# A change to a kernel

A Trainium2 kernel in raw Bass. Each change is traced through the code before it is run; then its result is given, and at the end why.

## The inputs

From the reference program:

~~~python
D_MODEL = 1024
BATCH = 1
SEQ = 512
DEPTH = 1
GLA_HEADS = 4
GLA_DK = 128
GLA_DV = 256
GLA_GATE_RANK = 16
GLA_GATE_NORM = 16.0
GLA_CHUNK = 64
SWA_HEADS = 16
SWA_KV_HEADS = 4
SWA_HEAD_DIM = 64
SWA_WINDOW = 128
SWA_BLOCK = 128
ROPE_THETA = 500000.0
ROPE_DIM = SWA_HEAD_DIM // 4
PEER_HEADS = 8
PEER_NKEYS = 128
PEER_EXPERTS = PEER_NKEYS * PEER_NKEYS
PEER_QDIM = 256
PEER_TOPK = 16
PEER_TOKEN_BLOCK = 128
NORM_EPS = 1e-6
GLA_KW = GLA_HEADS * GLA_DK
GLA_VW = GLA_HEADS * GLA_DV
SWA_QW = SWA_HEADS * SWA_HEAD_DIM
SWA_KVW = SWA_KV_HEADS * SWA_HEAD_DIM
IN_SPLITS = (GLA_KW, GLA_KW, GLA_VW, GLA_VW, GLA_GATE_RANK, SWA_QW, SWA_KVW, SWA_KVW, D_MODEL, D_MODEL)
IN_WIDTH = sum(IN_SPLITS)
IN_SPLIT_POINTS = tuple(int(v) for v in np.cumsum(IN_SPLITS)[:-1])
N_HEADS_A = 8
HEAD_DIM_A = 64
ROPE_DIM_A = HEAD_DIM_A // 4
NOPE_DIM_A = HEAD_DIM_A - ROPE_DIM_A
KV_RANK = 128
IDX_HEADS = 8
IDX_DIM = 32
IDX_ROPE_DIM = IDX_DIM // 4
TOPK_MAX = 256
N_HEADS_B = 8
def setup_inputs(seed=0):
    out = dict(first_inputs(seed))
    for name, value in second_inputs(seed + 1).items():
        if name != "x":
            out[name + "_2"] = value
    return out
def setup_inputs(seed=0):
    import zlib
    import numpy as np
    out = dict(_drawn_inputs(seed))
    spreads = {}
    factors = {'norm_mix_g': 3.385,
     'b_gk': 3.519,
     'gla_norm_g': 6.246,
     'q_norm_g': 8.0,
     'k_norm_g': 8.0,
     'attn_sinks': 64.0,
     'norm_ffn_g': 8.0,
     'w_peer_q': 3.375,
     'peer_sub_keys': 3.372,
     'peer_u': 3.667,
     'peer_v': 3.343,
     'g_mix_2': 3.458,
     'g_kv_2': 28.946,
     'g_out_a_2': 64.0,
     'g_out_b_2': 64.0,
     'g_ffn_2': 37.198}
    for name, (base, spread) in spreads.items():
        noise = np.random.default_rng([zlib.crc32(name.encode()), seed]).standard_normal(out[name].shape)
        drawn = base * np.exp(spread * noise) if base else spread * noise
        out[name] = jnp.asarray(drawn.astype(out[name].dtype))
    for name, factor in factors.items():
        out[name] = (out[name] * factor).astype(out[name].dtype)
    return out
~~~

## The kernel

This version passes the check below. Parts that the changes do not touch are left out, as marked.

~~~python
from contextlib import ExitStack
import numpy as np
import concourse.bass as bass
from concourse import mybir
F32 = mybir.dt.float32
F32R = mybir.dt.float32r
I32 = mybir.dt.int32
U32 = mybir.dt.uint32
ALU = mybir.AluOpType
ACT = mybir.ActivationFunctionType
AX = mybir.AxisListType
T, D = 512, 1024
NB = T // 128
NC = D // 128
# ... lines 15 to 20 left out
R = 2
UNIT = 2048
def const_table():
    p = np.arange(128)
    cols, at = [], {}
    def add(name, a):
        a = np.asarray(a, np.float32).reshape(128, -1)
        at[name] = (sum(c.shape[1] for c in cols), a.shape[1])
        cols.append(a)
# ... lines 30 to 49 left out
    add("one", np.ones((128, 1)))
    return np.concatenate(cols, 1), at
class Tok:
    def __init__(self, sem=None, value=None):
        self.sem, self.value, self.used = sem, value, False
class Queue:
    def __init__(self, sem):
        self.sem, self.items, self.last, self.pending = sem, [], None, []
    def __call__(self, emit, *waits, chain=True):
        waits = [w for w in flat(waits) if w is not None]
        if chain and self.last is not None:
            waits.append(self.last)
# ... lines 62 to 65 left out
        tok = Tok(self.sem)
        self.items.append((emit, waits, tok))
        self.last = tok
        return tok
    def number(self):
        n = 0
        for _, _, tok in self.items:
            if tok.sem is self.sem and tok.used:
                n += 1
                tok.value = n
    def play(self, eng):
        seen = {}
        for emit, waits, tok in self.items:
            need = {}
            for w in waits:
                k = id(w.sem)
                if w.value > need.get(k, (None, 0))[1]:
                    need[k] = (w.sem, w.value)
# ... lines 84 to 88 left out
            if tok.sem is not self.sem:
                ins.then_inc(tok.sem, 16)
            elif tok.used:
                ins.then_inc(self.sem, 1)
# ... lines 93 to 98 left out
def build(nc, inp, out, at, gbuf, hbuf, mod_d, dbg=None):
    with ExitStack() as ctx:
        def sem(name):
            return ctx.enter_context(nc.semaphore(name))
        ncst = sum(n for _, n in at.values())
        cst = ctx.enter_context(nc.sbuf_tensor("cst", [128, ncst], F32))
        Xt = ctx.enter_context(nc.sbuf_tensor("xres", [128, NB * D], F32))
        Hh = ctx.enter_context(nc.sbuf_tensor("ht_hi", [128, NC * T], F32R))
# ... lines 107 to 113 stand in the diff
        PSt = ctx.enter_context(nc.psum_tensor("ps", [128, 8 * 512], F32))
        P = Queue(sem("s_pe"))
        A = Queue(sem("s_act"))
        V = Queue(sem("s_dve"))
        G = Queue(sem("s_pool"))
        S = Queue(sem("s_sp"))
        engines = [P, A, V, G]
        def c(name):
# ... lines 122 to 124 left out
        HTh = Hh[:, :].rearrange("p (c t) -> p c t", c=NC)
        HTl = Hl[:, :].rearrange("p (c t) -> p c t", c=NC)
        ident = c("ident")
        one = c("one")
        dma_count = {}
        def dma(s, dst, src, *waits):
            dma_count[id(s)] = dma_count.get(id(s), 0) + 16
            tok = Tok(s, dma_count[id(s)])
            waits = [w for w in flat(waits) if w is not None]
            for w in waits:
                w.used = True
            S.items.append((lambda e: e.dma_start(dst, src), waits, tok))
            return tok
        def barrier(*more):
            toks = [e.last for e in engines if e.last is not None] + [m for m in flat(more)]
            for e in engines:
                e.pending = e.pending + toks
            return toks
        def at_(o, n):
            assert o + n <= SCR
            return scr[:, o:o + n]
        def parts_at(o, n):
            assert o + n <= SCR
            return scr_r[:, o:o + n]
        bank_free = [[] for _ in range(8)]
        bank_at = [0]
        def bank():
            b = bank_at[0] % 8
            bank_at[0] += 1
            free = bank_free[b]
            bank_free[b] = []
            return b, PSt[:, b * 512:(b + 1) * 512], free
        slot_sem = [sem(f"s_slot{i}") for i in range(R)]
        slot_free = [[] for _ in range(R)]
        slot_open = [True] * R
        part_free = [[] for _ in range(2)]
# ... lines 161 to 166 stand in the diff
            for k in range(count):
                planned(NC * n, wcols(w, a + n * k, n), raw=raw)
        def load(m):
            i = m % R
            view = ring[:, i * UNIT:(i + 1) * UNIT]
            toks = [dma(slot_sem[i], dst(view), src, slot_free[i] if k == 0 else [])
                    for k, (dst, src) in enumerate(plan[m][1])]
            slot_open[i] = False
            loaded.append((i, view, toks))
        def split(m):
            n, _, raw = plan[m]
            i, view, tl = loaded[m]
            if raw:
                ready.append((i, view, tl))
                return
            k = part_n[0] % 2
            part_n[0] += 1
# ... lines 184 to 194 stand in the diff
                going = False
                if len(loaded) < len(plan) and slot_open[len(loaded) % R]:
                    load(len(loaded))
                    going = True
# ... lines 199 to 205 stand in the diff
        def release(i, t):
            slot_free[i], slot_open[i] = [t], True
            pump()
        def take_cols(n=256):
            k, (hi, lo), t = take()
            return k, (cview(hi, n), cview(lo, n)), t
        def evac_parts(hi, lo, src, *waits):
            t1 = A(lambda e: e.activation(hi, src, ACT.Copy), *waits, chain=False)
            t2 = V(lambda e: e.tensor_tensor(lo, src, hi.bitcast(F32), ALU.subtract), *waits, t1, chain=False)
            return [t1, t2]
        def wcols(w, a, n, o=0, width=None):
            wd = width or n
            return (lambda v: v[:, 0:NC * wd].rearrange("p (c n) -> p c n", c=NC)[:, :, o:o + n],
                    w.rearrange("(c p) n -> p c n", p=128)[:, :, a:a + n])
        s_x = [sem(f"s_x{b}") for b in range(NB)]
        def load_x(*waits):
            return [dma(s_x[b], X[:, b, :], inp["x"][0, b * 128:(b + 1) * 128, :], waits) for b in range(NB)]
        t_x = load_x()
        s_cst = sem("s_cst")
        t_cst = dma(s_cst, cst[:, :], inp["cst"])
        small_n = [0]
        def small(dst, src, *waits):
            small_n[0] += 1
            return dma(sem(f"s_small{small_n[0]}"), dst, src, *waits)
# ... lines 230 to 233 left out
        def evac(dst, src, *waits):
            evac_i[0] += 1
            if evac_i[0] % 2:
                return A(lambda e: e.activation(dst, src, ACT.Copy), *waits, chain=False)
# ... lines 238 to 242 left out
        def transposes(src, dst, n, *waits, parted=False):
            toks = []
            for j0 in range(0, n, 4):
                k = min(4, n - j0)
                b, ps, free = bank()
# ... lines 248 to 251 left out
                pv = ps[:, 0:k * 128].rearrange("p (k t) -> p k t", k=k)
                t = evac_parts(*dst(j0, k), pv, t) if parted else [evac(dst(j0, k), pv, t)]
                bank_free[b] = t
                toks += t
            return toks
        def matmuls(ps, pairs, *waits):
            n = len(pairs)
            for i, (l, r) in enumerate(pairs):
                t = P(lambda e, i=i, l=l, r=r: e.matmul(ps, l, r, start=(i == 0), stop=(i == n - 1)),
                      waits if i == 0 else [], chain=False)
            return t
        def norm_T(gain, shift, o, rows, t_gain, meanwhile=None):
# ... lines 264 to 269 left out
            if meanwhile is not None:
                meanwhile()
            tl = [None, None]
            done = []
            def parted(b, turned):
                for j0, k, ps, t in turned:
                    bank_free[k] = evac_parts(HTh[:, j0:j0 + 4, b * 128:(b + 1) * 128],
                                              HTl[:, j0:j0 + 4, b * 128:(b + 1) * 128],
# ... lines 278 to 280 left out
            for b in range(NB):
                h = hb[b % 2]
                t = V(lambda e, b=b, h=h: e.scalar_tensor_tensor(
                    out=h, in0=X[:, b, :], scalar=ss[:, b:b + 1], in1=gain, op0=ALU.mult, op1=ALU.mult),
                    t_gain, t_r, tl[b % 2], chain=False)
                if shift is not None:
                    t = V(lambda e, h=h: e.tensor_tensor(h, h, shift, ALU.add), t)
                turned = []
                for j0 in (0, 4):
                    k, ps, free = bank()
                    for j in range(4):
                        t2 = P(lambda e, j=j, j0=j0, ps=ps, h=h: e.transpose(
                            ps[:, j * 128:(j + 1) * 128], h[:, (j0 + j) * 128:(j0 + j + 1) * 128], ident),
                            t, free if j == 0 else [], chain=False)
                    turned.append((j0, k, ps, t2))
                tl[b % 2] = t2
                if before is not None:
# ... lines 298 to 301 left out
        def three(lh, ll, rh, rl):
            return [(lh, rh), (lh, rl), (ll, rh)]
        def cols_major(wv, n0, th, tw):
            b, ps, free = bank()
            t = matmuls(ps, [x for cc in range(NC) for x in three(
                wv[0][:, cc, n0:n0 + 128], wv[1][:, cc, n0:n0 + 128], HTh[:, cc, :], HTl[:, cc, :])], th, tw, free)
            return b, ps, t
        def rows_major(wv, n, blk, th, tw):
            b, ps, free = bank()
            tk = slice(blk * 128, (blk + 1) * 128)
            t = matmuls(ps[:, 0:n], [x for cc in range(NC) for x in three(
                HTh[:, cc, tk], HTl[:, cc, tk], wv[0][:, cc, 0:n], wv[1][:, cc, 0:n])], th, tw, free)
            return b, ps, t
        def cview(v, n):
            return v[:, 0:NC * n].rearrange("p (c n) -> p c n", c=NC)
        def bc(ap, shape):
            return ap.broadcast_to(shape)
        def softmax_T(SS, H, L, PT, mrow, nrow, den, sink, es, logits, pt_free, fill):
            t_e, done = [], []
            def weights(g):
                hs = slice(4 * g, 4 * g + 4)
                t = V(lambda e: e.tensor_reduce(mrow[:, hs], SS[:, hs, :], AX.X, ALU.max), logits(g))
                if sink is not None:
                    t = V(lambda e: e.tensor_tensor(mrow[:, hs], mrow[:, hs], sink[:, hs], ALU.max))
                    V(lambda e: e.tensor_tensor(es[:, hs], sink[:, hs], mrow[:, hs], ALU.subtract))
                t = V(lambda e: e.tensor_scalar(nrow[:, hs], mrow[:, hs], -1.0, None, ALU.mult))
                for h in range(4 * g, 4 * g + 4):
                    t2 = A(lambda e, h=h: e.activation(SS[:, h, :], SS[:, h, :], ACT.Exp, bias=nrow[:, h:h + 1],
                                                       accum_out=den[:, h:h + 1]), t, chain=False)
                if sink is not None:
                    t2 = A(lambda e: e.activation(es[:, hs], es[:, hs], ACT.Exp), t)
                t_e.append(t2)
            def divided(g):
                hs = slice(4 * g, 4 * g + 4)
                if sink is not None:
                    V(lambda e: e.tensor_tensor(den[:, hs], den[:, hs], es[:, hs], ALU.add), t_e[g])
                V(lambda e: e.reciprocal(den[:, hs], den[:, hs]), t_e[g])
                return V(lambda e: e.tensor_tensor(SS[:, hs, :], SS[:, hs, :],
                                                   bc(den[:, hs].unsqueeze(2), [128, 4, L]), ALU.mult))
            def turned(g, t):
                for kt in range(L // 128):
                    b, ps, free = bank()
                    for j in range(4):
                        t2 = P(lambda e, j=j, kt=kt, ps=ps: e.transpose(
                            ps[:, j * 128:(j + 1) * 128], SS[:, 4 * g + j, kt * 128:(kt + 1) * 128], ident), t,
                            free if j == 0 else [], chain=False)
                    bank_free[b] = [A(lambda e, kt=kt, ps=ps: e.activation(
                        PT[:, kt, 4 * g:4 * g + 4, :], ps.rearrange("p (k t) -> p k t", k=4), ACT.Copy), t2, pt_free,
# ... lines 350 to 369 left out
        def log_sigmoid(z, t1, dst, *waits):
            t = A(lambda e: e.activation(t1, z, ACT.Abs), waits)
# ... lines 372 to 376 left out
        def dump(name, ap, *waits):
            if dbg is not None and name in dbg:
                shp = [s for s in ap.shape]
                o = nc.dram_tensor("dbg_" + name, shp, F32, kind="ExternalOutput").ap()
                s = sem("s_dbg_" + name)
                finish.append(dma(s, o, ap, [e.last for e in engines], waits))
# ... lines 383 to 399 left out
        wa, wb = [inp[f"w_branch_{k}"].rearrange("o a b -> (o a) b") for k in "ab"]
# ... lines 401 to 418 left out
        t_g = bcast(at_(0, D), row("norm_mix_g"))
        def gla():
            gain = at_(0, D)
            th = norm_T(gain, None, D, t_x, t_g, meanwhile=pump)
            bar = barrier()
# ... lines 424 to 440 left out
            i, v, tw = take_cols(128)
# ... lines 442 to 446 left out
            for dst in (QT, KT):
                for s in range(2):
                    i, v, tw = take_cols()
# ... lines 450 to 463 left out
            for s in range(4):
                i, v, tw = take_cols()
# ... lines 466 to 500 left out
            for s in range(4):
                i, v, tw = take_cols()
# ... lines 503 to 528 left out
            for blk in range(NB):
# ... lines 530 to 534 left out
                for half in range(2):
                    lo = half * 64
# ... lines 537 to 567 left out
            OAT = at_(OAT_O, 4096).rearrange("p (c t) -> p c t", c=NC)
# ... lines 569 to 574 left out
        th, OAT, bar, turn_a = gla()
        def sliding(w1, th, OAT, bar):
# ... lines 577 to 588 left out
            MA = X.rearrange("p b d -> p (b d)").rearrange("p (c t) -> p c t", c=NC)
            def branch_a():
                sg_free = [None] * 2
                for s in range(4):
                    i, v, tw = take_cols()
                    t_s = []
                    for j in range(2):
                        b, ps, t = cols_major(v, j * 128, th, tw)
                        t = A(lambda e, ps=ps, j=j: e.activation(SG[:, j, :], ps, ACT.Sigmoid), t, sg_free[j], chain=False)
                        bank_free[b] = [t]
                        t_s.append(t)
                        if j == 1:
                            part_free[i] = [P.last]
                        yield
                    i, v, tw = take()
                    w = cview(v, 256)
                    for j in range(2):
                        b, ps, free = bank()
                        t = matmuls(ps, [(w[:, cc, j * 128:(j + 1) * 128], OAT[:, cc, :]) for cc in range(NC)], tw, free)
# ... lines 608 to 614 left out
            def fill():
                next(rest, None)
            OBT = at_(OBT_O, 4096).rearrange("p (c t) -> p c t", c=NC)
            t_gq = [bcast(gq, row("q_norm_g"), bar), bcast(gk, row("k_norm_g"), bar), bcast(snk, row("attn_sinks"), bar)]
            cs = c("cos1").rearrange("p (b j) -> p b j", b=NB).unsqueeze(2)
            sn = c("sin1").rearrange("p (b j) -> p b j", b=NB).unsqueeze(2)
            def tidy(rows, ss, gain):
# ... lines 622 to 626 left out
                V(lambda e: e.tensor_tensor(hd, hd, bc(ss.unsqueeze(3), [128, 4, 4, 64]), ALU.mult), t_gq)
                V(lambda e: e.tensor_tensor(sq.rearrange("p (b h d) -> p b h d", b=NB, h=4), hd,
                                            bc(sq2(gain), [128, 4, 4, 64]), ALU.mult))
                tmp = [TM[:, 1024 + 128 * i:1152 + 128 * i].rearrange("p (b h j) -> p b h j", b=NB, h=4) for i in range(4)]
                sh = sq.rearrange("p (b h d) -> p b h d", b=NB, h=4)
                rope(sh[:, :, :, 0:8], sh[:, :, :, 8:16], bc(cs, [128, 4, 4, 8]), bc(sn, [128, 4, 4, 8]), tmp)
                return V(lambda e: e.tensor_copy(rows, sq.rearrange("p (b n) -> p b n", b=NB)))
            def sq2(gain):
                return gain.unsqueeze(1).unsqueeze(1)
# ... lines 636 to 643 left out
            for s in range(6):
                i, v, tw = take_cols()
                tp = []
                for blk in range(NB):
                    b, ps, t = rows_major(v, 256, blk, th, tw)
                    dst = SQb[:, blk, s * 256:(s + 1) * 256] if s < 4 else SK[:, blk, (s - 4) * 256:(s - 3) * 256]
                    t = evac(dst, ps[:, 0:256], t, bar)
                    bank_free[b] = [t]
                    tp.append(t)
                part_free[i] = [P.last]
# ... lines 654 to 670 left out
            for n in range(NB):
# ... lines 672 to 675 left out
                def logits(g, n=n, L=L, SSv=SSv, k0=k0, before=before):
                    h0 = 4 * g
                    for par in range(2):
                        b, ps, free = bank()
# ... lines 680 to 684 left out
                        t = V(lambda e, ps=ps, h0=h0, par=par, L=L, SSv=SSv: e.scalar_tensor_tensor(
                            out=SSv[:, h0 + par:h0 + par + 3:2, :], in0=ps[:, 0:2 * L].rearrange("p (m k) -> p m k", m=2),
                            scalar=0.125, in1=bc(band[:, 256 - L:256].unsqueeze(1), [128, 2, L]),
# ... lines 688 to 691 left out
                for g in range(4):
                    b, ps, free = bank()
# ... lines 694 to 708 left out
            t_gain = bcast(at_(12288, D), row("norm_ffn_g"), [e.last for e in engines])
            return OBT, MA, t_gain
        OBT, MA, t_gain = sliding(w1, th, OAT, bar)
        def join(w1, th, MA, OBT):
            GT = at_(0, 4096).rearrange("p (c t) -> p c t", c=NC)
            MT = at_(4096, 4096).rearrange("p (c t) -> p c t", c=NC)
            t_gate = [None] * NC
            for s in range(4):
                i, v, tw = take_cols()
                for j in range(2):
                    n = 2 * s + j
                    b, ps, t = cols_major(v, j * 128, th, tw)
                    t_gate[n] = A(lambda e, ps=ps, n=n: e.activation(GT[:, n, :], ps, ACT.Sigmoid), t, chain=False)
                    bank_free[b] = [t_gate[n]]
                part_free[i] = [P.last]
            for s in range(4):
                i, v, tw = take()
                w = cview(v, 256)
                for j in range(2):
                    n = 2 * s + j
                    b, ps, free = bank()
                    t = matmuls(ps, [(w[:, cc, j * 128:(j + 1) * 128], OBT[:, cc, :]) for cc in range(NC)], tw, free)
# ... lines 731 to 737 left out
            for s in range(4):
                i, v, tw = take()
                w = cview(v, 256)
                for blk in range(NB):
                    b, ps, free = bank()
                    t = matmuls(ps[:, 0:256], [(MT[:, cc, blk * 128:(blk + 1) * 128], w[:, cc, :]) for cc in range(NC)],
                                t_m, tw, free)
                    xv = X[:, blk, s * 256:(s + 1) * 256]
                    t = V(lambda e, xv=xv, ps=ps: e.tensor_tensor(xv, xv, ps[:, 0:256], ALU.add), t, t_x[blk], chain=False)
                    bank_free[b] = [t]
                    rows[blk] = [t, t_m]
# ... lines 749 to 797 stand in the diff
        def modulated(part, o, o_tmp, g_name, *waits):
            mod = at_(o, 2 * D)
            gb = at_(o_tmp, D)
            t_b = bcast(mod, mod_d[3072 * part:3072 * part + 2 * D], waits)
            t_g = bcast(gb, row(g_name), waits)
            gs = mod[:, D:2 * D]
            t = V(lambda e: e.scalar_tensor_tensor(out=gs, in0=gs, scalar=1.0, in1=gb, op0=ALU.add, op1=ALU.mult),
                  t_g, t_b)
            return mod[:, 0:D], gs, t
        s_gs, s_hs, s_hl = [[sem(f"s_{n}{i}") for i in range(2)] for n in ("gs", "hs", "hl")]
        s_gl = [sem(f"s_gl{i}") for i in range(3)]
        NU = 64
        def peer(gain, shift, gate_row, rows, t_gain, keys, nq, aside, later):
            th = norm_T(gain, shift, 0 if nq == 16 else 5112, rows, t_gain)
            bar = barrier()
# ... lines 813 to 815 left out
            for s in range(nq // 2):
                i, v, tw = take_cols()
                for j in range(2):
                    b, ps, t = cols_major(v, j * 128, th, tw)
                    t = evac(QP[:, :, 2 * s + j, :], ps.rearrange("p (b t) -> p b t", b=NB), t)
                    bank_free[b] = [t]
                    t_qp.append(t)
                part_free[i] = [P.last]
# ... lines 824 to 835 left out
            HL = [at_(o + 1024 + 128 * r, 128) for r in range(2)]
            HF = [at_(o + 1280 + 128 * r, 128) for r in range(2)]
            IX = [at_(o + 1536 + 128 * r, 128) for r in range(2)]
            GA = at_(o + 1792, 128).rearrange("p (h k) -> p h k", h=8)
            sm = at_(o + 1920, 8)
            o += 2048
            RT = at_(o, 1024).rearrange("p (r t) -> p r t", r=2)
            RG = parts_at(o + 1024, 1024).rearrange("p (r t) -> p r t", r=2)
# ... lines 844 to 851 stand in the diff
            t_h, t_g, t_w = {}, {}, {}
# ... lines 853 to 873 stand in the diff
                    b, ps, free = bank()
                    n = 4 if nq == 16 else 2
                    for m in range(n):
                        j = q * n + m
                        wd = 512 // n
                        t = matmuls(ps[:, m * wd:(m + 1) * wd],
                                    [(QP[:, tb, j, :], kv(j))], t_qp, tk, free if m == 0 else [])
                    t = A(lambda e, q=q, ps=ps: e.activation(SCS[tb][:, q * 512:(q + 1) * 512], ps, ACT.Copy), t,
                          chain=False)
                    bank_free[b] = [t]
                    toks.append(t)
                if tb == NB - 1 and ik is not None:
                    release(ik, P.last)
                return toks
            def top16(n, src, work, vals, idx, cost, *waits):
# ... lines 889 to 894 left out
                for g in range(n):
                    V(lambda e, g=g: e.match_replace(work[:, g, :], vals[:, g, 0:8], src[:, g, :], GONE), chain=False)
                yield cost
                for g in range(n):
                    V(lambda e, g=g: e.max(vals[:, g, 8:16], work[:, g, :]), chain=(g == 0))
                yield cost
                for g in range(n):
                    V(lambda e, g=g: e.max_index(idx[:, g, 8:16], vals[:, g, 8:16], work[:, g, :]), chain=(g == 0))
                yield cost
            t_rt = []
            def choose():
                t_sc = [scores(tb) for tb in range(NB)]
                turned = None
                for tb in range(NB):
# ... lines 909 to 912 left out
                    V(lambda e, Tv=Tv: e.tensor_tensor(CA, bc(Tv[:, :, 0, :].unsqueeze(3), [128, 8, 16, 16]),
                                                       bc(Tv[:, :, 1, :].unsqueeze(2), [128, 8, 16, 16]), ALU.add))
# ... lines 915 to 919 left out
                    for r in range(2):
                        V(lambda e, r=r: e.tensor_copy(HF[r], HL[r].bitcast(U32)))
                        V(lambda e, r=r: e.tensor_tensor(
                            EQ, bc(HF[r].rearrange("p (h k) -> p h k", h=8).unsqueeze(3), [128, 8, 16, 16]),
                            bc(it16.unsqueeze(1).unsqueeze(1), [128, 8, 16, 16]), ALU.is_equal))
                        yield 3.0
                        V(lambda e, r=r, Fv=Fv: e.tensor_tensor(EQ, EQ, bc(Fv[:, :, r, :].unsqueeze(2), [128, 8, 16, 16]),
# ... lines 927 to 930 left out
                    t = V(lambda e: e.tensor_tensor(GA, BV, bc(BV[:, :, 0:1], [128, 8, 16]), ALU.subtract), turned)
# ... lines 932 to 934 left out
                    t_ga = V(lambda e: e.tensor_tensor(GA, GA, bc(sm.unsqueeze(2), [128, 8, 16]), ALU.mult))
                    yield 8.0
                    b, ps, free = bank()
                    for r, src in enumerate((IX[0], IX[1], GA.rearrange("p h k -> p (h k)"))):
                        turned = P(lambda e, r=r, src=src, ps=ps: e.transpose(ps[:, r * 128:(r + 1) * 128], src, ident),
                                   t_ix, t_ga, free, chain=False)
                    tk = slice(tb * 128, (tb + 1) * 128)
                    t = A(lambda e, ps=ps, tk=tk: e.activation(
                        RT[:, :, tk], ps[:, 0:256].rearrange("p (r t) -> p r t", r=2), ACT.Copy), turned, chain=False)
                    t = evac_parts(RG[:, 0, tk], RG[:, 1, tk], ps[:, 256:384], turned)
                    bank_free[b] = t + [A.last]
                    t_rt.append(t)
# ... lines 947 to 952 stand in the diff
                    return dma(s_gs[u % 2], gbuf[gs, :, u, :].rearrange("g p n -> p g n"),
                               GS[u % 2].rearrange("p (g j) t -> p g (j t)", j=4)[:, gs, :], evacuated[u])
# ... lines 955 to 962 stand in the diff
                        r = k % 4
                        tk = slice(u * 32 + k * 4, u * 32 + k * 4 + 4)
                        t = V(lambda e, r=r, tk=tk: e.tensor_tensor(
                            OH[r][:, 0:2, :, :], bc(iota.unsqueeze(1).unsqueeze(1), [128, 2, 4, 128]),
                            bc(RT[:, :, tk].unsqueeze(3), [128, 2, 4, 128]), ALU.is_equal), oh_free[r], chain=False)
# ... lines 968 to 1017 stand in the diff
            Wp = [x.rearrange("p (s j t) -> p s j t", s=2, j=2) for x in Wp]
            w_free = [t_up] * 4
            def weigh(u):
                g = u // 2
                if u % 2 == 0 and g + 1 < NU // 2:
                    fetch(g + 1)
                t_w[u] = []
                for j in range(2):
                    m = (2 * u + j) % 4
                    hv = HB[g % 2][:, m, :]
# ... lines 1028 to 1032 left out
                    t = evac_parts(Wp[u % 4][:, 0, j, :], Wp[u % 4][:, 1, j, :], hv, t, w_free[u % 4])
                    t_w[u] += t
                if u % 2:
                    hb_free[g % 2] = t_w[u]
            free8 = [bank_free[b] for b in range(8)]
            t_y = [None] * 8
            def down(u):
                i, (vh, vl), tw = take()
                vh, vl = [x.rearrange("p (j n) -> p j n", j=2) for x in (vh, vl)]
                for blk in range(NB):
                    for s in range(2):
                        b = 2 * blk + s
                        tk, sl = slice(blk * 128, (blk + 1) * 128), slice(s * 512, (s + 1) * 512)
                        pairs = [x for j in range(2) for x in three(
                            Wp[u % 4][:, 0, j, tk], Wp[u % 4][:, 1, j, tk], vh[:, j, sl], vl[:, j, sl])]
                        for k, (l, r) in enumerate(pairs):
                            t_y[b] = P(lambda e, b=b, k=k, l=l, r=r: e.matmul(
                                PSt[:, b * 512:(b + 1) * 512], l, r, start=(u == 0 and k == 0),
                                stop=(u == NU - 1 and k == 5), skip_group_check=True),
                                [t_w[u], tw] if k == 0 else [], free8[b] if u == 0 and k == 0 else [], chain=False)
                w_free[u % 4] = P.last
                part_free[i] = [P.last]
            gate = at_(0, D)
            t_gate = bcast(gate, gate_row, bar, list(t_g.values())) if gate_row is not None else None
            weigh(0)
            for u in range(NU):
                if u + 1 < NU:
# ... lines 1060 to 1064 left out
            for blk in range(NB):
                for s in range(2):
# ... lines 1067 to 1069 left out
                    if gate_row is None:
                        t = V(lambda e, xv=xv, ps=ps: e.tensor_tensor(xv, xv, ps, ALU.add), t_y[b], chain=False)
                        bank_free[b] = [t]
                    else:
                        y = at_(1024 + 512 * b, 512)
                        t = V(lambda e, ps=ps, s=s, y=y: e.tensor_tensor(y, ps, gate[:, s * 512:(s + 1) * 512], ALU.mult),
                              t_y[b], t_gate, chain=False)
                        bank_free[b] = [t]
                        t = G(lambda e, xv=xv, y=y: e.tensor_tensor(xv, xv, y, ALU.add), t, chain=False)
                    rows[blk].append(t)
            return rows, after
        def keys1():
            i, v, tw = take()
            return i, (lambda j: v[:, j * 128:(j + 1) * 128]), tw
# ... lines 1084 to 1090 stand in the diff
        t_ga1 = bcast(ga1, mod_d[2 * D:3 * D], bar, t_ms)
        def sparse(w2, th, bar):
            QA = at_(0, 2048).rearrange("p (b n) -> p b n", b=NB)
            KRP = at_(2048, 512).rearrange("p (b n) -> p b n", b=NB)
            IKP = at_(2560, 512).rearrange("p (b r n) -> p b r n", b=NB, r=4)
            RTMP = at_(3072, 1024)
            M2 = at_(8192, 1792).rearrange("p (b n) -> p b n", b=NB)
            LATN = at_(9984, 512).rearrange("p (b n) -> p b n", b=NB)
# ... lines 1099 to 1104 left out
            MIX = at_(16128, 4096).rearrange("p (b n) -> p b n", b=NB)
# ... lines 1106 to 1118 left out
            t_gkv = bcast(gkv, row("g_kv_2"), bar)
            t_pos = small(POS, inp["positions_2"], bar)
            t_wuv = small(WUV, inp["w_uv_2"].rearrange("o r h d -> (o r) (h d)"), bar)
            t_z = G(lambda e: e.memset(WUK, 0.0))
            t_z2 = G(lambda e: e.memset(KRP, 0.0))
            uk = inp["w_uk_2"].rearrange("(j r) n k -> r n j k", r=2)
# ... lines 1125 to 1127 left out
            V(lambda e: e.tensor_tensor(a3(ANG), bc(PF.unsqueeze(2), [128, NB, 12]), bc(c("inv").unsqueeze(1), [128, NB, 12]),
                                        ALU.mult))
            V(lambda e: e.tensor_scalar(KK, ANG, 1.0 / TWO_PI, MAGIC, ALU.mult, ALU.add))
            V(lambda e: e.tensor_scalar(KK, KK, MAGIC, None, ALU.subtract))
# ... lines 1132 to 1146 left out
            def rows_to(dst, n, toks):
                i, (hi, lo), tw = take()
                for blk in range(NB):
                    b, ps, t = rows_major((cview(hi, n), cview(lo, n)), n, blk, th, tw)
                    t = evac(dst[:, blk, :], ps[:, 0:n], t)
                    bank_free[b] = [t]
                    toks.append(t)
                part_free[i] = [P.last]
# ... lines 1155 to 1171 left out
            t_rqa = rope(QAh[:, :, :, 0:8], QAh[:, :, :, 8:16], bc(ca.unsqueeze(2), [128, 4, 8, 8]),
                         bc(sa.unsqueeze(2), [128, 4, 8, 8]), tmp4(256, "p (b h j) -> p b h j", b=4, h=8), t_cos, t_qa, t_m2)
            t_riq = rope(IQh[:, :, :, 0:4], IQh[:, :, :, 4:8], bc(ci.unsqueeze(2), [128, 4, 8, 4]),
                         bc(si.unsqueeze(2), [128, 4, 8, 4]), tmp4(128, "p (b h j) -> p b h j", b=4, h=8))
# ... lines 1176 to 1196 left out
            for n in range(NB):
                L = 128 * (n + 1)
                SS = at_(0, 8 * L).rearrange("p (h k) -> p h k", h=8)
                PT = at_(4096, 8 * L).rearrange("p (k h q) -> p k h q", h=8, q=128)
                tok = slice(n * 128, n * 128 + 128)
                t_ql = []
                for par in range(2):
                    b, ps, free = bank()
# ... lines 1205 to 1210 left out
                    t_ql.append(t)
# ... lines 1212 to 1214 left out
                else:
                    am = AM[:, 0:L]
                    rl_free = [None, None]
                    for h in range(8):
                        b, ps, free = bank()
                        lo = (h % 4) * 32
                        t = matmuls(ps[:, 0:L], [(IQT[lo:lo + 32, h // 4, tok], IKT[lo:lo + 32, 0:L])], free)
# ... lines 1222 to 1237 left out
                def logits(g, n=n, L=L, SS=SS, am=am, t_am=t_am, before=before, tok=tok, t_ql=t_ql):
                    for h in range(4 * g, 4 * g + 4):
                        lo = (h % 2) * 64
                        b, ps, free = bank()
                        t = matmuls(ps[:, 0:L], [(QL[:, h, :], LATT[:, 0:L]),
                                                 (QAT[lo:lo + 64, h // 2, tok], KRT[lo:lo + 64, 0:L])], t_ql, free)
# ... lines 1244 to 1250 left out
                for hh in range(2):
                    b, ps, free = bank()
# ... lines 1253 to 1263 left out
            bar = barrier()
            return M2, MIX, bar
        M2, MIX, bar = sparse(w2, th, bar)
        def forgetting(w2, th, M2, MIX, bar):
# ... lines 1268 to 1292 left out
            for k, dst in enumerate((QBT, KBT)):
                for s in range(2):
                    i, v, tw = take_cols()
# ... lines 1296 to 1302 left out
            for s in range(2):
                i, v, tw = take_cols()
# ... lines 1305 to 1313 left out
            for n in range(NB):
                L = 128 * (n + 1)
                SS = at_(0, 8 * L).rearrange("p (h k) -> p h k", h=8)
                PT = at_(4096, 8 * L).rearrange("p (k h q) -> p k h q", h=8, q=128)
                tok = slice(n * 128, n * 128 + 128)
                def logits(g, n=n, L=L, SS=SS, before=before, tok=tok):
                    for h in range(4 * g, 4 * g + 4):
                        lo = (h % 2) * 64
# ... lines 1322 to 1338 left out
            bar = barrier()
            return bar
        bar = forgetting(w2, th, M2, MIX, bar)
        def mixed(MIX, ga1, bar):
# ... lines 1343 to 1363 left out
            for s in range(4):
                i, v, tw = take()
# ... lines 1366 to 1392 left out
        for b in range(NB):
            t_n = V(lambda e, b=b: e.scalar_tensor_tensor(out=X[:, b, :], in0=X[:, b, :], scalar=ssf[:, b:b + 1], in1=gf,
                                                          op0=ALU.mult, op1=ALU.mult), t, t_gf, chain=False)
            finish.append(dma(sem(f"s_out{b}"), out[0, b * 128:(b + 1) * 128, :], X[:, b, :], t_n))
# ... lines 1397 to 1402 left out
        def _(e):
            S.play(e)
            for w in finish:
                e.wait_ge(w.sem, w.value)
# ... lines 1407 to 1443 left out
def make(nc, sent, at, dbg=None):
    inp = {k: nc.dram_tensor(f"in_{k}", v.shape, mybir.dt.from_np(v.dtype), kind="ExternalInput").ap()
# ... lines 1446 to 1449 left out
    mod_d = nc.dram_tensor("mod_d", (6 * D,), F32, kind="Internal").ap()
# ... lines 1451 to 1459 left out
~~~

## The check

Each version is built for the chip and then run in the instruction-level simulator with its race detector on. The run must end, and the outputs must be finite and agree with the reference within bounds. A version can fail by a data race, a semaphore race, a deadlock, NaN or inf, wrong values, a read of memory that it has not written, or a refusal by the build. The simulator fills memory that was never written with NaN and refuses most reads of bytes that still belong to an earlier tile.

## Change 1, to the kernel above

~~~diff
--- before.py
+++ after.py
@@ -107,7 +107,7 @@
         Hl = ctx.enter_context(nc.sbuf_tensor("ht_lo", [128, NC * T], F32R))
         ring = ctx.enter_context(nc.sbuf_tensor("ring", [128, R * UNIT], F32))
         parts = ctx.enter_context(nc.sbuf_tensor("parts", [128, 2 * 2 * UNIT], F32R))
-        SCR = 26624
+        SCR = 26632
         with nc.sbuf_tensor("scr_parts", [128, SCR], F32R) as scr_r:
             pass
         scr = ctx.enter_context(nc.sbuf_tensor("scr", [128, SCR], F32))
@@ -161,6 +161,7 @@
         part_n = [0]
         plan, loaded, ready = [], [], []
         at_unit = [-1]
+        put_off, lows = [False], []
         def planned(n, *pieces, raw=False):
             plan.append((n, pieces, raw))
         def plan_cols(w, a, count, n=256, raw=False):
@@ -184,11 +185,17 @@
             hi = parts[:, 2 * k * UNIT:2 * k * UNIT + n]
             lo = parts[:, (2 * k + 1) * UNIT:(2 * k + 1) * UNIT + n]
             t1 = A(lambda e: e.activation(hi, view[:, 0:n], ACT.Copy), tl, part_free[k], chain=False)
-            t2 = V(lambda e: e.tensor_tensor(lo, view[:, 0:n], hi.bitcast(F32), ALU.subtract), tl, t1, part_free[k],
-                   chain=False)
-            slot_free[i], slot_open[i] = [t1, t2], True
+            free, toks = part_free[k], [t1]
             part_free[k] = []
-            ready.append((k, (hi, lo), [t1, t2]))
+            ready.append((k, (hi, lo), toks))
+            def low():
+                toks.append(V(lambda e: e.tensor_tensor(lo, view[:, 0:n], hi.bitcast(F32), ALU.subtract), tl, t1, free,
+                              chain=False))
+                slot_free[i], slot_open[i] = toks, True
+            if put_off[0]:
+                lows.append(low)
+            else:
+                low()
         def pump():
             going = True
             while going:
@@ -199,7 +206,12 @@
                 if len(ready) < len(loaded) and len(ready) <= at_unit[0] + 1:
                     split(len(ready))
                     going = True
+        def catch_up():
+            while lows:
+                lows.pop(0)()
+            pump()
         def take():
+            catch_up()
             at_unit[0] += 1
             pump()
             return ready[at_unit[0]]
@@ -749,49 +761,48 @@
                 release(i, P.last)
             return rows
         rows = join(w1, th, MA, OBT)
-        s_mw, s_mb, s_md = [[sem(f"s_{n}{k}") for k in range(2)] for n in ("mw", "mb", "md")]
+        s_mw, s_mb, s_md = [[sem(f"s_{n}{k}") for k in range(m)] for n, m in (("mw", 2), ("mb", 4), ("md", 2))]
         def modulation(o, o_c, bar):
             ct = at_(o_c, 8)
             mw = [at_(o + 1024 * k, 1024).rearrange("p (c n) -> p c n", c=NC) for k in range(2)]
             tm = at_(o + 2048, 1024).rearrange("p (c n) -> p c n", c=NC)
-            bd = [at_(o + 3072 + 256 * k, 256) for k in range(2)]
-            md = [at_(o + 3584 + 256 * k, 256) for k in range(2)]
+            bd = [at_(o + 3072 + 128 * k, 128) for k in range(4)]
+            md, sums = [[at_(o + 3584 + 256 * j + 128 * k, 128) for k in range(2)] for j in range(2)]
             t_c = small(ct, inp["c_2"], bar)
             t_c = A(lambda e: e.activation(ct, ct, ACT.Silu), t_c)
             wa = inp["w_ada_2"].rearrange("o (c p) n -> p (o c) n", p=128)
-            w_free, b_free, stored, t_w, t_b = [bar, bar], [bar, bar], [None, None], [None, None], [None, None]
-            tm_free = None
+            w_free, b_free, stored, t_w, t_b = [bar, bar], [bar] * 4, [None, None], [None, None], [None] * 4
+            sum_free = [None, None]
             def fetch(s):
-                t_w[s % 2] = dma(s_mw[s % 2], mw[s % 2], wa[:, :, 128 * s:128 * s + 128], w_free[s % 2])
-                if s % 2 == 0:
-                    k = s // 2 % 2
-                    t_b[k] = dma(s_mb[k], bd[k][0:1, :], inp["b_ada_2"][:, 128 * s:128 * s + 256], b_free[k])
+                cols = slice(128 * s, 128 * s + 128)
+                t_w[s % 2] = dma(s_mw[s % 2], mw[s % 2], wa[:, :, cols], w_free[s % 2])
+                t_b[s % 4] = dma(s_mb[s % 4], bd[s % 4][0:1, :], inp["b_ada_2"][:, cols], b_free[s % 4])
             def close(s, b, ps, t):
-                k, h = s // 2 % 2, s % 2 * 128
-                t = V(lambda e: e.tensor_tensor(
-                    md[k][0:1, h:h + 128], ps[0:1, 0:128], bd[k][0:1, h:h + 128], ALU.add),
-                    t, t_b[k], stored[k], chain=False)
+                k = s % 2
+                t = V(lambda e: e.tensor_tensor(md[k][0:1, :], ps[0:1, 0:128], bd[s % 4][0:1, :], ALU.add),
+                      t, t_b[s % 4], stored[k], chain=False)
                 bank_free[b] = [t]
-                if s % 2:
-                    b_free[k] = t
-                    stored[k] = dma(s_md[k], mod_d.rearrange("(o n) -> o n", o=1)[:, 128 * s - 128:128 * s + 128],
-                                    md[k][0:1, :], t)
+                b_free[s % 4] = t
+                stored[k] = dma(s_md[k], mod_d.rearrange("(o n) -> o n", o=1)[:, 128 * s:128 * s + 128],
+                                md[k][0:1, :], t)
             fetch(0)
+            fetch(1)
             summed = None
             for s in range(48):
-                w = mw[s % 2]
-                w_free[s % 2] = G(lambda e, w=w: e.tensor_tensor(tm, w, bc(ct.unsqueeze(2), [128, NC, 128]), ALU.mult),
-                                  t_c, t_w[s % 2], tm_free)
-                for n in (4, 2, 1):
-                    t = G(lambda e, n=n: e.tensor_tensor(tm[:, 0:n, :], tm[:, 0:n, :], tm[:, n:2 * n, :], ALU.add))
+                k = s % 2
+                w_free[k] = G(lambda e, k=k: e.tensor_tensor(tm, mw[k], bc(ct.unsqueeze(2), [128, NC, 128]), ALU.mult),
+                              t_c, t_w[k])
+                for n in (4, 2):
+                    G(lambda e, n=n: e.tensor_tensor(tm[:, 0:n, :], tm[:, 0:n, :], tm[:, n:2 * n, :], ALU.add))
+                t = G(lambda e, k=k: e.tensor_tensor(sums[k], tm[:, 0, :], tm[:, 1, :], ALU.add), sum_free[k])
                 yield
                 if summed is not None:
                     close(*summed)
-                if s + 1 < 48:
-                    fetch(s + 1)
+                if s + 2 < 48:
+                    fetch(s + 2)
                 b, ps, free = bank()
-                tm_free = matmuls(ps[0:1, 0:128], [(one, tm[:, 0, :])], t, free)
-                summed = s, b, ps, tm_free
+                sum_free[k] = t = matmuls(ps[0:1, 0:128], [(one, sums[k])], t, free)
+                summed = s, b, ps, t
             close(*summed)
             t_ms.extend(stored)
         t_ms = []
@@ -844,8 +855,9 @@
             WT = at_(o + 2048, 2048).rearrange("p (r j t) -> p r j t", r=2, j=2)
             GS = [at_(4096 * r, 4096).rearrange("p (i t) -> p i t", t=32) for r in range(2)]
             OH = [parts_at(8192 + 2048 * r, 2048).rearrange("p (s q n) -> p s q n", s=4, q=4) for r in range(4)]
+            HS = [at_(16384 + 512 * r, 512).rearrange("p (m q i) -> p m q i", m=2, q=2) for r in range(4)]
             GB = [at_(12288 + 2048 * r, 2048).rearrange("p (b j t) -> p b j t", b=16, j=4) for r in range(3)]
-            HB = [at_(SCR - 4096 + 2048 * r, 2048).rearrange("p (j t) -> p j t", j=4) for r in range(2)]
+            HB = [at_(22528 + 2048 * r, 2048).rearrange("p (j t) -> p j t", j=4) for r in range(2)]
             ik, kv, tk = keys()
             it16 = c("iota")[:, 0:16]
             iota = c("iota")
@@ -853,21 +865,26 @@
             def keep(u):
                 t_h[u] = dma(s_hs[u % 2], hbuf[u // 2][:, 1024 * (u % 2):1024 * (u % 2) + 1024],
                              WT[:, u % 2, :, :].rearrange("p j t -> p (j t)"), t_h[u])
-            def up(u):
-                i, (uh, ul), tw = take()
+            unit = {}
+            def up(u, j):
+                if j == 0:
+                    unit[u] = take()
+                    if u > 0:
+                        keep(u - 1)
+                    t_h[u] = []
+                else:
+                    catch_up()
+                i, (uh, ul), tw = unit[u]
                 uh, ul = [x.rearrange("p (c j n) -> p c j n", c=NC, j=2) for x in (uh, ul)]
-                if u > 0:
-                    keep(u - 1)
-                t_h[u] = []
-                for j in range(2):
-                    b, ps, free = bank()
-                    t = matmuls(ps, [x for cc in range(NC) for x in three(
-                        uh[:, cc, j, :], ul[:, cc, j, :], HTh[:, cc, :], HTl[:, cc, :])], tw, free)
-                    t = A(lambda e, j=j, ps=ps: e.activation(WT[:, u % 2, j, :], ps, ACT.Gelu),
-                          t, t_h[u - 2] if u > 1 else bar, chain=False)
-                    bank_free[b] = [t]
-                    t_h[u].append(t)
-                part_free[i] = [P.last]
+                b, ps, free = bank()
+                t = matmuls(ps, [x for cc in range(NC) for x in three(
+                    uh[:, cc, j, :], ul[:, cc, j, :], HTh[:, cc, :], HTl[:, cc, :])], tw, free)
+                t = A(lambda e: e.activation(WT[:, u % 2, j, :], ps, ACT.Gelu),
+                      t, t_h[u - 2] if u > 1 else bar, chain=False)
+                bank_free[b] = [t]
+                t_h[u].append(t)
+                if j == 1:
+                    part_free[i] = [P.last]
             def scores(tb):
                 toks = []
                 for q in range(4):
@@ -947,6 +964,12 @@
             def spread():
                 routed = [P.last, V.last, t_rt]
                 oh_free = [routed] * 4
+                hs_free = [routed] * 4
+                adding = []
+                def add(u, k, r, t):
+                    gv = GS[u % 2][:, :, 4 * k:4 * k + 4].rearrange("p i t -> p t i")
+                    hs_free[r] = evacuated[u] = V(lambda e: e.tensor_tensor(
+                        gv, gv, HS[r].rearrange("p m q i -> p (m q) i"), ALU.add), t, chain=False)
                 gs_free = [routed] * 2
                 def store(u, m):
                     gs = slice(8 * m, 8 * m + 8)
@@ -955,8 +978,12 @@
                 evacuated = {}
                 for u in range(17):
                     for k in range(8):
-                        if u > 0 and k % 2 == 0:
-                            gs_free[(u - 1) % 2] = t_g[u - 1] = store(u - 1, k // 2)
+                        if u == 16 and adding:
+                            add(*adding.pop(0))
+                        if u > 0 and k % 2 == 0 and k > 0:
+                            gs_free[(u - 1) % 2] = t_g[u - 1] = store(u - 1, k // 2 - 1)
+                        if u > 0 and k == 7:
+                            gs_free[(u - 1) % 2] = t_g[u - 1] = store(u - 1, 3)
                         if u == 16:
                             yield 0
                             continue
@@ -968,50 +995,58 @@
                         t = G(lambda e, r=r, tk=tk: e.tensor_tensor(
                             OH[r][:, 2:4, :, :], bc(OH[r][:, 1:2, :, :].bitcast(F32), [128, 2, 4, 128]),
                             bc(RG[:, :, tk].bitcast(F32).unsqueeze(3), [128, 2, 4, 128]), ALU.mult), t, chain=False)
-                        b, ps, free = bank()
-                        for q in range(4):
-                            t2 = matmuls(ps[:, q * 128:(q + 1) * 128],
-                                         [(OH[r][:, 0, q, :], OH[r][:, 2 + p, q, :]) for p in range(2)],
-                                         t, free if q == 0 else [])
+                        t_hs = []
+                        for m in range(2):
+                            b, ps, free = bank()
+                            pv = ps.rearrange("p (q s i) -> p q s i", q=2, s=2)
+                            for q in range(2):
+                                t2 = matmuls(pv[:, q, :, :], [(OH[r][:, 0, 2 * m + q, :], OH[r][:, 2:4, 2 * m + q, :])],
+                                             t, free if q == 0 else [])
+                            A(lambda e, u=u, k=k, m=m, pv=pv: e.activation(
+                                GS[u % 2][:, :, 4 * k + 2 * m:4 * k + 2 * m + 2].rearrange("p i t -> p t i"),
+                                pv[:, :, 0, :], ACT.Copy), t2, gs_free[u % 2], chain=False)
+                            t3 = A(lambda e, r=r, m=m, pv=pv: e.activation(HS[r][:, m, :, :], pv[:, :, 1, :], ACT.Copy),
+                                   t2, hs_free[r], chain=False)
+                            bank_free[b] = [t3]
+                        adding.append((u, k, r, t3))
+                        if len(adding) > 2:
+                            add(*adding.pop(0))
                         oh_free[r] = t2
-                        t3 = A(lambda e, u=u, k=k, ps=ps: e.activation(
-                            GS[u % 2][:, :, 4 * k:4 * k + 4].rearrange("p i t -> p t i"),
-                            ps.rearrange("p (t i) -> p t i", t=4), ACT.Copy), t2, gs_free[u % 2], chain=False)
-                        bank_free[b] = [t3]
                         yield GROUP
-                    evacuated[u] = t3
-            spare = 8.0
-            GROUP = spare / 4
+            spare = 4.0
+            GROUP = spare / 2
             at_u, owed = 0, 0.0
             for work in (choose, spread):
+                put_off[0] = work is spread
                 for cost in work():
                     owed += cost
                     while owed >= spare:
                         owed -= spare
-                        if at_u < NU:
-                            up(at_u)
+                        if at_u < 2 * NU:
+                            up(at_u // 2, at_u % 2)
                             at_u += 1
-                            next(aside, None)
-                            if work is choose:
+                            if at_u % 2 == 0:
                                 next(aside, None)
-            assert at_u < NU - 1
+            put_off[0] = False
+            assert at_u < 2 * NU - 4
             gb_free, hb_free, t_gb, t_hb = [None] * 3, [None] * 2, [None] * 3, [None] * 2
             def fetch(g):
                 t_gb[g % 3] = dma(s_gl[g % 3], GB[g % 3].rearrange("p b j t -> p (b j t)"),
                                   gbuf[g].rearrange("p b n -> p (b n)"), gb_free[g % 3], list(t_g.values()))
                 t_hb[g % 2] = dma(s_hl[g % 2], HB[g % 2].rearrange("p j t -> p (j t)"), hbuf[g], hb_free[g % 2],
                                   t_h[2 * g], t_h[2 * g + 1])
-            while at_u < NU:
-                if at_u == NU - 1:
+            while at_u < 2 * NU:
+                if at_u == 2 * NU - 2:
                     for _ in aside:
                         pass
                     bar = [P.last, A.last, V.last, G.last, t_ms]
                     gb_free, hb_free = [bar] * 3, [bar] * 2
-                up(at_u)
-                if at_u == NU - 1:
+                up(at_u // 2, at_u % 2)
+                if at_u == 2 * NU - 2:
                     fetch(0)
                 at_u += 1
-                next(aside, None)
+                if at_u % 2 == 0:
+                    next(aside, None)
             keep(NU - 1)
             t_up = P.last
             Wp = [Hh[:, 2048 * r:2048 * r + 2048] for r in range(2)] + [Hl[:, 2048 * r:2048 * r + 2048] for r in range(2)]
@@ -1084,7 +1119,7 @@
         def modulation1():
             return modulated(0, 4096, 6144, "g_mix_2", P.last, A.last, V.last, t_ms)
         rows, (sh1, gs1, t_mod) = peer(at_(12288, D), None, None, rows, t_gain, keys1, 16,
-                                       modulation(SCR - 4096, 18312, [e.last for e in engines]), modulation1)
+                                       modulation(22528, 26624, [e.last for e in engines]), modulation1)
         th = norm_T(gs1, sh1, 0, rows, t_mod)
         bar = barrier()
         ga1 = at_(SCR - 1024, D)
~~~

### Trace

1. Hunks in order.
 - `SCR = 26632`: scratch grows by 8 words, and every `SCR - x` offset moves by 8.
 - `split`: hi goes to A at once. The lo subtraction on V becomes `low()`, optionally deferred to `lows`; slot opening moves with it.
 - `catch_up`, `take`: flush `lows`, then pump.
 - `modulation`: four `bd` of 128 words, two `md`, two `sums`; `s_mb` has 4 semaphores; fetch depth 2.
 - `HS` at 16384..18432; `HB` literal at 22528.
 - `up(u, j)`: half a unit per call.
 - `spread`: one 256-column matmul per q, two banks per k, hi to GS, lo to HS, a V add two steps late, stores shifted.
 - Pacing loop in halves; `modulation(22528, 26624, ...)`.

2. Space. Scratch gains 32 bytes per partition. The printed large tensors take 4×16384 + 32768 + 106528 = 204832 bytes; `cst` and the left-out lines cannot be totalled, so the small growth is left there. `scr_r` uses the same SCR, so the alias still matches. `ct` occupies 26624..26632, within `assert o + n <= SCR`.

3. Can `take()` return a unit whose lo has not been emitted? That would leave `tw` without t2 and let P read unwritten parts. Say unit a is current, so `at_unit`=a.
 - The pump after take(a) splits a+1 if it is loaded; with R=2, a and a+1 hold different slots.
 - With put_off, low(a+1) sits in `lows`. `up(u,1)` calls `catch_up`: low(a+1) is emitted, its slot opens, a+3 loads. The split test `len(ready) <= at_unit[0] + 1` reads a+2 <= a+1, so there is no further split.
 - take(a+1): `lows` is empty, `at_unit`=a+1, and the pump splits a+2 (deferred). `ready[a+1]` already has `[t1, t2]`.
 At the switch to spread, a+1 was split with its low immediate. The raw key unit is released in `scores`, before the first `yield`, so K+2 is loaded before take(K+1) finishes. When `put_off` goes False at an odd `at_u`, `up(.,1)` flushes; at an even one, `take` does.

4. Deferred-low hazards. `free` is saved before `part_free[k] = []`, and for a split unit `slot_open` becomes True only inside `low()`, so no load overwrites `view` before V reads it. hi is next overwritten after `part_free`=[P.last], set at j==1; those matmuls waited on both tokens. Every wait names a token created earlier in build order, and each queue plays in that order, so no wait cycle can form.

5. `up` halves. `keep(u-1)` runs at `up(u,0)`, after both Gelu tokens of u-1 are in `t_h[u-1]`. WT[u%2] waits on `t_h[u-2]`, by then a DMA token. The lambda's u, j and ps are locals of one call.

6. Modulation. At o=22528: mw 22528..24576, tm ..25600, bd ..26112, md 26112..26368, sums 26368..26624. All disjoint, and `ct` is beyond.
 - s=0: fetch(0) and fetch(1) are done; G multiplies, folds by 4 and 2, then writes sums[0]. After the yield, fetch(2) waits `w_free[0]`, and P reads sums[0].
 - s=2: G writes sums[0] after `sum_free[0]`, the matmul of s=0. close(1) comes first, then fetch(4) into bd[0], with `b_free[0]` set by close(0) at s=1.
 - s=47: no fetch; the final close stores columns 6016..6144. Together 48×128 = 6144.
 tm is now used by G alone, with chained calls and lanes of the same core, so dropping `tm_free` removes no needed wait. `stored` holds the last token of each `s_md`, and close s waits for store s-2. Only two semaphores are added.

7. Matmul shapes. `pv[:, q, :, :]` is [2,128], columns 256q..256q+256 of one bank. The right side `OH[r][:, 2:4, 2 * m + q, :]` is [128,2,128] F32R. Does q=1 with start damage q=0? The group at q=0 is already complete, and the Trainium skill's PSUM page says start clears bits, not data. Old result: hi plus lo accumulated. New result: s=0 is hi, s=1 is lo, added later. HS index `(m q)` equals t = 2m+q, matching GS column 4k+2m+q. Values agree up to fp32 rounding order.

8. Bank use. A's two reads wait t2, the last q, and `bank_free[b] = [t3]` is the second read. m=1 takes another bank, so P and A never meet in one bank. V's add reads no PSUM.

9. HS reuse. At step k, A writes HS[k%4] after `hs_free[r]`. After step k-1 the pending adds are k-2 and k-1, so the add of k-4 is emitted and its token is in place. Add k waits t3, which follows the GS copies on A; the PSUM page states ScalarE's queue is strict FIFO. A's GS writes at other k touch different t columns.

10. Stores. Store m=0 of u-1 is issued at k=2 of u. After k=1 the pending adds are (u,0) and (u,1), so `evacuated[u-1]` is the add of (u-1,7). k=4 and k=6 give m=1 and 2; k=7 gives m=3. For u=16: k=0 pops (15,6), k=1 pops (15,7), and k=2 stores. GS[u%2] is rewritten by A after `gs_free`, the m=3 store of u-2, issued at k=7 of u-1. Its semaphore value counts all four stores. V's add waits t3 behind that same wait.

11. Does HS overlap live data? RT, RG and WT start at base+2048, with base set in left-out lines. The old `ct` at 18312 had to avoid live bytes; `sm` ends at base+1928, which is 18312 for base 16384. RT then begins at 18432, exactly HS's end. HS covers only choose's HL, HF, IX, GA, sm and the 1024 words below, none used by spread. The first write waits `routed`, with P.last (transposes) and V.last. For the second peer the base is likewise unseen; RT must start at or above 16384, since OH ends there.

12. GB[2] covers HS, but fetch(0) comes after `bar = [P.last, A.last, V.last, G.last, t_ms]`, and all adds were emitted by then. HB overlaps modulation's buffers; `for _ in aside` drains them first. `at_u == 2 * NU - 2` is reached if the assert `at_u < 124` holds. Spread contributes 128×2/4 = 64 halves. Choose's costs are partly left out; a total passing the old 63-unit assert almost implies the new one.

13. `ga1` at SCR-1024 = 25608..26632 touches `ct`, whose last reader G precedes its `bar` wait. The add has two SBUF fp32 inputs, both starting at partition 0, which is legal on VectorE.

14. Weighing. No fault emerged. The riskiest new access is P reading a deferred `lo`; it closes with `catch_up()` in both `take` and the j=1 branch. The remaining doubt lies in the unseen scratch base and choose costs. The forecast is a pass.

Verdict before the run: it passes the check (chance of passing: 86 in 100).

### Result

The version failed with a data race.

~~~text
PsumBankConflict: PSUM bank conflict (core 0): PE WRITE(ps) and the earlier DVE READ(ps) both use PSUM bank 6, partitions 0-31, and nothing orders them: the earlier instruction is DVE instruction #1047 and engine PE is only synchronized with DVE instructions through #1044.
Prior Instruction I-8640 : DVE TensorTensor wait:S[s_md1]>=192 out=[dt.float32@scr_set+26240:[[26632, 1], [1, 128]]] in=[dt.float32@ps_set+3072:[[4096, 1], [1, 128]], dt.float32@scr_set+25728:[[26632, 1], [1, 128]]] op=AluOpType.add  update:S[s_dve]++1
Current Instruction I-18378 :  PE Matmult wait:S[s_pool]>=116 out=[dt.float32@ps_set+3072:[[4096, 128], [1, 256]]] in=[dt.float32r@scr_parts_set+9216:[[26632, 128], [512, 2], [1, 128]], dt.float32r@scr_parts_set+8192:[[26632, 128], [1, 128]]] start_tensor_calc=True stop_tensor_calc=True tile_size=(128, 128) tile_position=(0, 0) 
~~~

## Trying a fix

The prior instruction is a `close` in `modulation`: it writes `md[1]` at 26240 and reads `bd[1]` at 25728. After its wait for 192, twelve stores on `s_md1`, it is the one of s=25. PE then writes bank 6 from `OH[0]`, the m=0, q=0 matmul of `spread`. `bank()` empties `bank_free[b]`, and `modulation` refills it only in `close`, one `next(aside, None)` later. Between two such calls `spread` used to take four banks and `up` two, six in all. The change's `for m in range(2)` makes that eight plus two, so the rotation reaches the pending bank while its list is empty. Step 8 missed this. A repair must withhold the bank until `close`. Doing so in `bank()` keeps the split, the deferral and the pacing. The other printed takers in that stretch refill the list at once.

~~~diff
--- before.py
+++ after.py
@@ -149,5 +149,8 @@
         bank_free = [[] for _ in range(8)]
         bank_at = [0]
+        lent = []
         def bank():
+            while bank_at[0] % 8 in lent:
+                bank_at[0] += 1
             b = bank_at[0] % 8
             bank_at[0] += 1
@@ -784,4 +787,5 @@
                 bank_free[b] = [t]
                 b_free[s % 4] = t
+                lent.clear()
                 stored[k] = dma(s_md[k], mod_d.rearrange("(o n) -> o n", o=1)[:, 128 * s:128 * s + 128],
                                 md[k][0:1, :], t)
@@ -802,4 +806,5 @@
                     fetch(s + 2)
                 b, ps, free = bank()
+                lent.append(b)
                 sum_free[k] = t = matmuls(ps[0:1, 0:128], [(one, sums[k])], t, free)
                 summed = s, b, ps, t
~~~

At most one bank is lent: each `close` clears it before the next matmul of `modulation` takes another. The other seven rotate with their lists already filled, and the lent bank returns carrying the V token. All waits still name tokens made earlier, so no cycle arises. `for _ in aside` drains the generator before `down` uses all eight banks. No space is added. What remains is a second fault hidden behind this one, in the deferred `low`, HS or the unseen scratch base. Chance of passing: 86 in 100.

The patched version passed the check.

The run confirms that the reported conflict is gone and that no other fault hid behind it in the check; the patched version was not run on a chip. The patch cures the fault: `bank()` passes over the lent bank until `close` records its reader. It gives up one of eight banks in the rotation meanwhile. "A repair must withhold the bank" is too strong: closing at once would record the reader before the eighth call, and advancing `aside` every half unit would leave five calls in `spread` between two advances. Neither was run.

## Why change 1 failed

The rule comes from the printed allocator: `bank()` hands out a bank with whatever `bank_free[b]` holds, so a bank whose reader is not yet recorded may not come round again. `modulation` records its reader only in `close(*summed)`, after a `yield`; before the change the rotation was too short to return by then. `close` also replaces the newer user's `bank_free[b]` with its own token.

A chip can be harmed: the Trainium skill's PSUM page says that a TensorE write overlapping a VectorE read in one bank × quadrant is a collision. Without overlap `close` may still read overwritten sums (not run).

The trace in hindsight. Step 8 went wrong: "m=1 takes another bank, so P and A never meet in one bank. V's add reads no PSUM." That the HS add reads no PSUM is true. But the step weighed only banks released within the same k step and passed over V's other reader, `close`. Since `close` also drops the newer user's A token, P and A could meet in one bank too. Step 6 followed `modulation`'s buffers and semaphores through `close` but never asked how long `ps` stays live across the `yield`.

The assumption was that a bank returned by `bank()` always carries its reader's token. Counting the calls per `next(aside, None)`, beside the wrap in `bank_at[0] % 8`, would have tested it.

Step 14 therefore ranked the wrong access as riskiest. The counts in steps 2, 6 and 12 (204832 bytes, 6144 columns, 64 halves) hold, and the patched version leaves them as they are.

To carry over. When a change adds calls to a rotating bank allocator, count the calls made while any interleaved generator holds a bank whose release token is not yet recorded; with the allocator as first printed, and nothing else ordering the pending reader before the new write, the count must stay below the eight banks. Otherwise the reader must be recorded sooner or the allocator must pass over the held bank, as the patch does.
